# A change to a kernel

A Trainium2 kernel in Tile. Each change is traced through the code before it is run; then its result is given, and at the end why.

## The inputs

From the reference program:

~~~python
D_MODEL = 2048
BATCH = 1
SEQ = 256
DEPTH = 2
GRID_W = 64
CTX_LEN = 256
EPS = 1e-6
NA_HEADS = 16
NA_HEAD_DIM = 128
NA_WIDTH = NA_HEADS * NA_HEAD_DIM
NA_KH = 8
NA_KW = 16
SSD_HEAD_DIM = 64
SSD_WIDTH = D_MODEL
SSD_HEADS = SSD_WIDTH // SSD_HEAD_DIM
SSD_GROUPS = 8
SSD_HPG = SSD_HEADS // SSD_GROUPS
SSD_STATE = 128
SSD_CONV = 5
SSD_CHUNK = 128
SSD_XBC = SSD_WIDTH + 2 * SSD_GROUPS * SSD_STATE
SC_WIDTH = D_MODEL
SC_CONV = 3
MIX_WIDTH = NA_WIDTH + SSD_WIDTH
COL_Q = 0
COL_GATE_A = COL_Q + NA_WIDTH
COL_Z = COL_GATE_A + NA_WIDTH
COL_K = COL_Z + SSD_WIDTH
COL_V = COL_K + NA_WIDTH
COL_XBC = COL_V + NA_WIDTH
COL_DT = COL_XBC + SSD_XBC
EVEN_IN = COL_DT + 2 * SSD_HEADS
ODD_IN = 4 * SC_WIDTH
N_EVEN = (DEPTH + 1) // 2
N_ODD = DEPTH // 2
kernel_name = 'hybrid_natten_ssd_shortconv_dit'
_drawn_inputs = setup_inputs
def setup_inputs(seed: int = 0) -> dict:
    key = jax.random.key(seed)
    ks = jax.random.split(key, 21)
    nrm = jax.random.normal
    dt0 = jnp.exp(jax.random.uniform(ks[11], (N_EVEN, 2, SSD_HEADS), minval=float(np.log(1e-3)), maxval=float(np.log(1e-1))))
    return {
        'x': nrm(ks[0], (BATCH, SEQ, D_MODEL), jnp.float32),
        'c': nrm(ks[1], (BATCH, D_MODEL), jnp.float32),
        'ctx': nrm(ks[2], (BATCH, CTX_LEN, D_MODEL), jnp.float32),
        'c_ctx': nrm(ks[3], (D_MODEL,), jnp.float32),
        'ada_w': nrm(ks[4], (DEPTH, D_MODEL, 3 * D_MODEL), jnp.float32) * (0.5 * D_MODEL ** -0.5),
        'ada_b': nrm(ks[5], (DEPTH, 3 * D_MODEL), jnp.float32) * 0.02,
        'norm_g': 1.0 + 0.05 * nrm(ks[6], (DEPTH, D_MODEL), jnp.float32),
        'na_ssd_w_in': nrm(ks[7], (N_EVEN, D_MODEL, EVEN_IN), jnp.float32) * D_MODEL ** -0.5,
        'ssd_conv_w': nrm(ks[8], (N_EVEN, SSD_CONV, SSD_XBC), jnp.float32) * SSD_CONV ** -0.5,
        'ssd_conv_b': nrm(ks[9], (N_EVEN, SSD_XBC), jnp.float32) * 0.02,
        'ssd_a_log': jnp.log(jax.random.uniform(ks[10], (N_EVEN, 2, SSD_HEADS), minval=1.0, maxval=16.0)),
        'ssd_dt_bias': dt0 + jnp.log(-jnp.expm1(-dt0)),
        'ssd_d': 1.0 + 0.1 * nrm(ks[12], (N_EVEN, SSD_HEADS), jnp.float32),
        'ssd_norm_g': 1.0 + 0.05 * nrm(ks[13], (N_EVEN, SSD_WIDTH), jnp.float32),
        'q_norm_g': 1.0 + 0.05 * nrm(ks[14], (N_EVEN, NA_HEAD_DIM), jnp.float32),
        'k_norm_g': 1.0 + 0.05 * nrm(ks[15], (N_EVEN, NA_HEAD_DIM), jnp.float32),
        'na_rpb': nrm(ks[16], (N_EVEN, NA_HEADS, 2 * NA_KH - 1, 2 * NA_KW - 1), jnp.float32) * 0.1,
        'na_ssd_w_out': nrm(ks[17], (N_EVEN, MIX_WIDTH, D_MODEL), jnp.float32) * MIX_WIDTH ** -0.5,
        'sc_w_in': nrm(ks[18], (N_ODD, D_MODEL, ODD_IN), jnp.float32) * D_MODEL ** -0.5,
        'sc_conv_w': nrm(ks[19], (N_ODD, SC_CONV, SC_WIDTH), jnp.float32) * SC_CONV ** -0.5,
        'sc_w_out': nrm(ks[20], (N_ODD, SC_WIDTH, D_MODEL), jnp.float32) * SC_WIDTH ** -0.5,
    }
def setup_inputs(seed=0):
    import zlib
    import numpy as np
    out = dict(_drawn_inputs(seed))
    spreads = {}
    factors = {'ctx': 3.036,
     'ssd_conv_b': 8.0,
     'ssd_d': 7.602,
     'ssd_norm_g': 4.706,
     'q_norm_g': 8.0,
     'k_norm_g': 8.0,
     'na_rpb': 64.0}
    for name, (base, spread) in spreads.items():
        noise = np.random.default_rng([zlib.crc32(name.encode()), seed]).standard_normal(out[name].shape)
        drawn = base * np.exp(spread * noise) if base else spread * noise
        out[name] = jnp.asarray(drawn.astype(out[name].dtype))
    for name, factor in factors.items():
        out[name] = (out[name] * factor).astype(out[name].dtype)
    return out
~~~

## The kernel

This version passes the check below. Parts that the changes do not touch are left out, as marked.

~~~python
from collections import defaultdict, deque
from contextlib import ExitStack
import concourse.bass as bass
import concourse.tile as tile
from concourse import mybir
from concourse._compat import with_exitstack
F32 = mybir.dt.float32
F32R = mybir.dt.float32r
AF = mybir.ActivationFunctionType
ALU = mybir.AluOpType
AX = mybir.AxisListType
D = 2048
KB = 16
EPS = 1e-6
COL_Q, COL_G, COL_Z, COL_K, COL_V, COL_X = 0, 2048, 4096, 6144, 8192, 10240
COL_B, COL_C, COL_DT = 12288, 13312, 14336
# ... lines 17 to 60 left out
                return n / 1.2 + 3, 190
            if ins[0].dtype == F32R:
                return 9 + 0.434 * n, 190
            return 2 * max(55, n / 1.2) * (0.27 if cols == 32 else 0.52 if cols == 64 else 1) + (80 if cols < 128 else 0), 190
        if e == "DVE":
            if op == "Memset":
                return n * 0.26 + 60, 90
            if op in ("Reciprocal", "TensorReduce"):
                return n * 1.04 + 70, 90
            if len([a for a in ins if self.size(a) >= n]) >= 2 or op == "ISA" or self.psum(ins):
                return n * 1.22 + 70, 90
            return n * 0.6 + 130, 90
        if e == "ACT":
            return n * 0.85 + 150 + (200 if len(outs) > 1 else 0), 100
        if e == "POOL":
            return (n * 186 if n < 70 else n * 2.4) + 150, 60
        return 60, 0
    @staticmethod
    def psum(aps):
        return any(a.tensor.name.startswith("bank") for a in aps)
    def add(self, b):
        i = b.ins
        e, op = self.NAMES[str(i.engine).split(".")[-1]], i.opcode
        ins = [x.bass_ap for x in i.ins if hasattr(x, "bass_ap")]
        outs = [x.bass_ap for x in i.outs if hasattr(x, "bass_ap")]
        ki, ko = [k for a in ins for k in self.keys(a)], [k for a in outs for k in self.keys(a)]
        s = self.t[e]
        for k in ki:
            s = max(s, self.w[k] + 60)
        for k in ko:
            s = max(s, 0.0 if e == "PE" else self.w[k] + 60, self.r[k] + 60)
        if op == "DMACopy":
            n = 4
            for _, c in outs[0].ap:
                n *= c
            self.t[e] = s + 450
            if e == "SP":
                self.dma = max(self.dma, s + 1000) + n / self.RATE
                done = free = self.dma + 1000
            else:
                done = free = max(self.dma, s + 1000) + n / self.RATE + 2500
        else:
            d, lat = self.cost(e, op, i, ins, outs)
            if e == "DVE" and not self.psum(ins + outs) and self.pool[0] <= s < self.pool[1]:
                s = self.pool[1]
            if e == "POOL":
                self.pool = (s, s + d)
            self.t[e] = s + d
            free, done = s + d, s + d + lat
        for k in ki:
            self.r[k] = max(self.r[k], free)
            self.last[k[0]] = max(self.last[k[0]], free)
        for k in ko:
            self.w[k] = done
            self.last[k[0]] = max(self.last[k[0]], done)
        return b
class Task:
    def __init__(self, gen, tmps=0, halves=0, late=0):
        self.gen, self.tmps, self.halves, self.late, self.cond, self.on = gen, tmps, halves, late, None, False
@with_exitstack
def kernel_body(ctx: ExitStack, tc, x, cx, ada0, w0, adaT, w_in, w_out, sc_in, sc_out, rpb, small, const,
                       strict, rows, scr, out):
    nc = tc.nc
    PS = bass.MemoryType.PSUM
    sb = ctx.enter_context(tc.tile_pool(name="sb", bufs=1))
    pj = ctx.enter_context(tc.tile_pool(name="pj", bufs=1, space=PS))
    dr = ctx.enter_context(tc.tile_pool(name="dr", bufs=1, space=bass.MemoryType.DRAM))
    ctx.enter_context(tc.manual_schedule())
    V, S, G, T, DMA = nc.vector, nc.scalar, nc.gpsimd, nc.tensor, nc.sync
    DMA2 = nc.scalar
    plan = Plan()
    E = plan.add
    def st(shape, tag, dt=F32, name=None):
        return sb.tile(list(shape), dt, tag=tag, name=name or tag, bufs=1)
    def drt(shape, name):
        return dr.tile(list(shape), F32, name="dram_" + name)
    GEM = (range(0, 16), range(16, 48), range(48, 64))
    NTMP, NHALF, NRAW, NW = 9, 8, 5, 3
    free_t = [st([128, 512], f"tmp{k}") for k in range(NTMP)]
    free_h = [st([128, 256], f"half{k}") for k in range(NHALF)]
# ... lines 141 to 149 stand in the diff
    xrow.append(st([128, D], "KL", name="x1"))
    more.append(st([128, 1024], "QL", name="rawL"))
    sz, xtm, yi = st([128, 4, 256], "sz"), st([128, 2, 512], "xtm"), st([128, 4, 256], "yi")
    PTs = st([128, 2, 4, 256], "PT")
    PT = [PTs[:, k] for k in range(2)]
    spare = [t.rearrange("p a b -> p (a b)") for t in (PT[0], PT[1])]
    free_r += spare
    once = [t.rearrange("p a b -> p (a b)") for t in (xtm, yi)]
    free_r += once
    spare_names = {t.tensor.name for t in spare + more}
    once_names = {t.tensor.name for t in once}
    def take(pool):
        b = min(pool, key=lambda a: plan.last[a.tensor.name])
        pool[:] = [a for a in pool if a is not b]
        return b
    tmp, half, raw_ = (lambda: take(free_t)), (lambda: take(free_h)), (lambda: take(free_r))
    two = lambda ap: ap.rearrange("p (a b) -> p a b", a=2)
    four = lambda ap: ap.rearrange("p (a b) -> p a b", a=4)
    bits = {}
    def mm(o, l, r, start, stop):
        if start:
            bits[o.tensor.name] = o.shape[0] == 128 and o.shape[-1] == 512
        E(T.matmul(o, l, r, start=start, stop=stop, skip_group_check=True))
    def turn(o, i):
        k = i.shape[0]
        bits[o.tensor.name] = False
        E(T.transpose(o, i, ident if k == 128 else ident[:k, :k]))
    urgent, side, back = [], [], []
    got = set()
    HOR = ((urgent, 4500.0), (side, 2500.0), (back, 1500.0))
    budget = [NTMP, NHALF]
    reserve = [0]
    def spawn(q, gen, tmps=0, halves=0, late=0):
        q.append(Task(gen, tmps, halves, late))
    def cap(task, tmps, halves):
        budget[0] += task.tmps - tmps
        budget[1] += task.halves - halves
        task.tmps, task.halves = tmps, halves
    def begin(task):
        if task.on:
            return True
        if task.tmps > budget[0] or task.halves > budget[1]:
            return False
        budget[0] -= task.tmps
        budget[1] -= task.halves
        task.on = True
        run(None, task)
        return True
    def run(q, task):
        while True:
            try:
                task.cond = next(task.gen)
            except StopIteration:
                cap(task, 0, 0)
                task.cond = "end"
                return
            if task.cond[0] != "cap":
                return
            cap(task, *task.cond[1:])
    def grow(task):
        _, t, h = task.cond
        if t - task.tmps > budget[0] or h - task.halves > budget[1]:
            return False
        cap(task, t, h)
        return True
    def may(task, hor, isurg):
        eng, aps, nb = task.cond
        if eng == "if":
            return aps()
        if eng == "grow":
            return grow(task)
        if nb and len(free_b) < nb + (0 if isurg else reserve[0]):
            return False
        if eng == "DVE":
            lows_try()
        now, t = plan.t["PE"], plan.t["ACT" if eng == "AQ" else eng]
        rdy = plan.ready(aps)
        if eng == "AQ":
            return t <= now + hor and rdy <= t
        if hor < 2000 and nb and sorted(plan.last[b.tensor.name] for b in free_b)[nb - 1] + 3000 > now:
# ... lines 230 to 242 left out
    def pump():
        splits_try()
        again = True
        while again:
            again = False
            for q, hor in HOR[:2] if hold[0] else HOR:
                for task in list(q):
# ... lines 250 to 254 left out
                    if may(task, hor, q is urgent):
# ... lines 256 to 262 left out
    def force(ok, qs=(urgent, side)):
        pump()
        while not ok():
            best = None
            for q in qs:
                for task in list(q):
# ... lines 269 to 282 left out
                    if best is None or when_ < best[0]:
                        best = (when_, q, task)
            if best is None:
                raise RuntimeError("nothing to emit: " + str([(k, t.on, t.cond if t.cond is None else t.cond[0],
# ... lines 287 to 291 left out
            sweep(best[1])
            pump()
    def banks(n):
        force(lambda: len(free_b) >= n)
        return [take(free_b) for _ in range(n)]
    def bank(*full_):
        if not full_:
            return take(free_b)
        b = min(free_b, key=lambda a: (bits.get(a.tensor.name) is not full_[0], plan.last[a.tensor.name]))
        free_b[:] = [a for a in free_b if a is not b]
        return b
    def give(pool, *bs):
        pool.extend(bs)
    W_ = lambda eng, *aps, nb=0: (eng, aps, nb)
    when = lambda f: ("if", f, 0)
    sm = st([128, NSMALL], "small")
    E(DMA2.dma_start(sm[:, :NFIRST], small[:, :NFIRST]))
    cs_ = st([128, NCONST], "const")
    E(DMA2.dma_start(cs_[:, :CFIRST], const[:, :CFIRST]))
    P_ = lambda n: sm[:, _off[n][0]:_off[n][1]]
    C_ = lambda n: cs_[:, _coff[n][0]:_coff[n][1]]
    ident, strip, mask, mid, mhalf = C_("ident"), C_("strip"), C_("mask"), C_("mid"), C_("mhalf")
    U, ONES, L = strip[:, 0:128], strip[:, 128:256], strip[:, 256:384]
    loads, wq = deque(), deque()
    pos = dict(load=0, split=0, use=0)
    RAW, HL = {}, {}
    onload = {}
    later = deque()
    DOTS, WHOLE = (3, 4, 5, 6, 7), ()
    static = [True]
    gate = [False]
    started = [False]
    ngem = [0]
    def issue():
        while (loads or later) and (free_r or (loads and callable(loads[0]))):
            if loads and loads[0] is None:
                if not gate[0]:
                    return
                loads.popleft()
                continue
            if loads and callable(loads[0]):
                loads.popleft()()
                continue
            if later and (not loads or (ngem[0] < loads[0][7] and len(RAW) - ngem[0] >= 5 - loads[0][7])):
                kind, key, w, r0, nb, c0, n = later.popleft()
                ngem[0] += 1
            elif loads:
                kind, key, w, r0, nb, c0, n, _ = loads.popleft()
            else:
                return
            raw = raw_()
            v = raw[:, :nb * n].rearrange("p (b c) -> p b c", b=nb)
            if w is ada0 or w is w0 or w is adaT:
                E(DMA.dma_start(raw, w[r0]))
            else:
                E(DMA.dma_start(v, w[r0:r0 + nb * 128, c0:c0 + n].rearrange("(b p) c -> p b c", p=128)))
            RAW[key] = (raw, v)
    nw = [0]
    room = [2]
    def weight(w, r0, nb, c0, n):
        loads.append(("w", nw[0], w, r0, nb, c0, n, room[0]))
        nw[0] += 1
    lows = deque()
    free_w, in_use = deque(range(NW)), deque()
    def place():
        in_use.append(free_w.popleft())
        return in_use[-1]
    def split():
        k = pos["split"]
        raw, v = RAW.pop(k)
        nb, n = v.shape[1], v.shape[2]
        w = place()
        if n == 64:
            while lows:
                low_part()
            W = WH[w].rearrange("p (b c) -> p b c", b=nb)
            E(S.copy(W[:, :, :64], v))
            E(V.tensor_tensor(out=W[:, :, 64:], in0=v, in1=W[:, :, :64].bitcast(F32), op=ALU.subtract))
            HL[k] = (W, None)
            pos["split"] += 1
# ... lines 372 to 378 stand in the diff
        pos["split"] += 1
    def low_part():
        k, H, Lo, v, raw = lows.popleft()
        E(V.tensor_tensor(out=Lo, in0=v, in1=H.bitcast(F32), op=ALU.subtract))
        HL[k] = (H, Lo)
        give_raw(raw)
        issue()
    def lows_try():
        while lows and not hold[0] and plan.ready([lows[0][1]]) <= max(plan.t["PE"], plan.t["DVE"]) + 200:
            low_part()
    def cast_half(b):
        if not b:
            place()
            pos["split"] += 1
        raw, v = RAW[0]
        E((S.copy, V.tensor_copy)[b](WH[0].rearrange("p (b c) -> p b c", b=2)[:, b], v[:, b]))
    def low_half0(b):
        raw, v = RAW[0]
        H, Lo = (w[0].rearrange("p (b c) -> p b c", b=2) for w in (WH, WL))
        E(V.tensor_tensor(out=Lo[:, b], in0=v[:, b], in1=H[:, b].bitcast(F32), op=ALU.subtract))
        if b:
            RAW.pop(0)
            give_raw(raw)
            issue()
    def splits_try():
        if hold[0] or static[0]:
            return
        lows_try()
        while free_w and pos["split"] in RAW:
            if plan.ready([RAW[pos["split"]][1]]) > max(plan.t["PE"], plan.t["ACT"]) + 300:
                return
            split()
            lows_try()
    def use(ahead=0):
        k = pos["use"] + ahead
        while pos["split"] <= k:
            while pos["split"] not in RAW:
                issue()
                if pos["split"] not in RAW:
                    force(lambda: pos["split"] in RAW, (urgent, side, back))
            split()
        while k not in HL:
            low_part()
        splits_try()
        return HL.pop(k)
    def used():
        pos["use"] += 1
        w = in_use.popleft()
        if w is not None:
            free_w.append(w)
        splits_try()
    def q_ada(j, *parts):
        for part in range(2):
            if parts and part not in parts:
                continue
            for q in range(4):
                if part and j in DOTS:
                    loads.append(("a", ("dot", j, q), ada0, 8 * j + 4 + q, 1, 0, 1024, 2))
                elif j in DOTS and q > 1:
                    loads.append(("a", ("dot", j, 2 + q), ada0, 8 * j + q, 1, 0, 1024, 2))
                else:
                    loads.append(("a", ("ada", j, part, q), ada0, 8 * j + 4 * part + q, 4, 0, 256, 2))
    def q_proj(w, c0, nc_, rows=D):
# ... lines 442 to 449 stand in the diff
            free_r.append(raw)
    def later_loads():
        started[0] = True
        free_r[:] = [a for a in free_r if a.tensor.name not in spare_names]
        for q, blocks in enumerate(GEM):
            for h in range(2):
                for m in blocks:
                    later.append(("g", ("gem", m, h), adaT, 2 * m + h, 1, 0, 1024))
    CX = lambda a: COL_X + a * 512
    CK, CV, CQ, CG = (lambda a: COL_K + a * 512), (lambda a: COL_V + a * 512), (lambda a: a * 512), (lambda a: COL_G + a * 512)
    cpad = st([128, KB, 32], "Btm", name="cpad")
    zero = tmp()
    E(V.memset(zero, 0.0))
    E(V.memset(cpad, 0.0))
    cth = st([128, 32], "cth")
    E(S.activation(cth, sm[:, 0:32], AF.Tanh, scale=0.5))
    E(V.scalar_tensor_tensor(out=cth, in0=cth, scalar=1.0, in1=sm[:, 0:32], op0=ALU.add, op1=ALU.mult))
    csil = st([128, 32], "csil")
    E(V.tensor_scalar(out=csil, in0=cth, scalar1=0.5, scalar2=None, op0=ALU.mult))
    E(V.tensor_copy(cpad[:, :, 0], csil[:, 0:16]))
    E(V.tensor_copy(cpad[:, :, 1], csil[:, 16:32]))
    def w_seg(j, *cs):
        for c in cs:
            weight(w0, 4 * j + (CK, CV, CQ, CX).index(c), 2, 0, 512)
    q_ada(0)
    w_seg(0, CK, CV)
    loads.append(None)
    loads.append(lambda: x_load(2))
    w_seg(0, CQ)
    loads.append(lambda: x_load(3))
    w_seg(0, CX)
    weight(w_in, 0, 2, COL_B, 256)
    q_ada(1)
    NAMES = {j: "KVQXB" if j == 7 else "XVQBK" if j % 2 == 0 else "KVQBX" for j in range(1, 8)}
    def q_w(j, i):
        key = NAMES[j][i]
        if key == "B":
            weight(w_in, j * 256, 2, COL_B, 256)
        else:
            w_seg(j, dict(K=CK, V=CV, Q=CQ, X=CX)[key])
    def q_dot(j, *qs):
        for q in qs:
            if j in DOTS:
                loads.append(("a", ("dot", j, q), ada0, 8 * j + 4 + q, 1, 0, 1024, 2))
    def q_rowsA(j):
        for q in (2, 3, 0, 1)[:4 if j in WHOLE else 2]:
            loads.append(("a", ("dot", j, 2 + q if q > 1 else 6 + q), ada0, 8 * j + q, 1, 0, 1024, 2))
    def q_ada2(j):
        for q in range(0 if j in WHOLE else 2):
            loads.append(("a", ("ada", j, 0, q), ada0, 8 * j + q, 4, 0, 256, 2))
    q_w(1, 0)
    q_w(1, 1)
    for j in range(1, 7):
        q_w(j, 2)
        if j + 1 in DOTS:
            q_ada2(j + 1)
            q_dot(j + 1, 2)
            q_dot(j + 1, 3)
        else:
            q_ada(j + 1)
        q_w(j, 3)
        if j + 1 in DOTS:
            q_rowsA(j + 1)
        q_w(j, 4)
        if j == 3:
            loads.append(lambda: E(DMA.dma_start(sm[:, NFIRST:], small[:, NFIRST:])))
            loads.append(lambda: E(DMA.dma_start(cs_[:, CFIRST:], const[:, CFIRST:])))
        q_w(j + 1, 0)
        q_dot(j + 2, 0)
        q_w(j + 1, 1)
        q_dot(j + 2, 1)
    for i in (2, 3, 4):
        q_w(7, i)
    loads.append(later_loads)
    order = list(range(0, 6)) + list(range(8, 16)) + [6, 7]
    ssd_cols = lambda s: [(w_in, COL_B + s * 256, 256), (w_in, COL_C + s * 256, 256), (w_in, COL_X + s * 512, 512),
                          (w_in, COL_Z + s * 512, 512)]
    q_proj(w_in, CG(0), 512)
    for r0 in (0, 1024):
        weight(w_in, r0, 8, COL_DT, 64)
    for j_ in ssd_cols(0)[1::2]:
        q_proj(*j_)
    for a in range(1, 4):
        qk = [(w_in, CQ(a), 512), (w_in, CK(a), 512)]
        gv = [(w_in, CG(a), 512), (w_in, CV(a), 512)][::-1 if a in () else 1]
        for j_ in qk + gv + ssd_cols(a) if a < 3 else qk + ssd_cols(a) + gv:
            q_proj(*j_)
    for ns in ((0, 512), (1024,), (1536,)):
        for ip in order:
            for c0 in ns:
                room[0] = 1
                weight(w_out, ip * 256, 2, c0, 512)
# ... lines 542 to 614 left out
    def chunk(kb0, kind, ps, first, last, lhs=None):
        H, Lo = use()
        nb = H.shape[1]
        for j in range(nb):
            kb = kb0 + j
            aH, aL = (hH[kb], hL[kb]) if lhs is None else lhs(kb)
# ... lines 621 to 748 left out
        H, Lo = use()
# ... lines 750 to 754 left out
        H, Lo = use()
# ... lines 756 to 814 left out
    def cast(i):
        if pos["split"] <= i:
            assert pos["split"] == i and free_w and i in RAW, (i, pos, list(free_w), sorted(k for k in RAW if type(k) is int))
# ... lines 818 to 830 left out
    def block(j):
# ... lines 832 to 844 left out
        after = defaultdict(list)
# ... lines 846 to 872 left out
        for s_, (key, t) in enumerate(run_):
# ... lines 874 to 882 left out
            if key in "KVX":
                if not first:
                    ps = carry.pop(0)
                elif waiting.get((j, s_)) is not None:
# ... lines 887 to 910 left out
            out_s = s_ < 13 and ps is not None
# ... lines 912 to 932 left out
    def first():
# ... lines 934 to 947 left out
        def high(kb, c):
            if hH[kb] is None:
# ... lines 950 to 957 left out
        def lows_(kb, c):
            if hL[kb] is None:
# ... lines 960 to 1038 left out
        def k_lat(k, term):
            for t in range(2):
                if k == 0 and term == 0:
                    box["K", t] = bank()
                H, Lo = (w[0].rearrange("p (b c) -> p b c", b=2) for w in (WH, WL))
# ... lines 1044 to 1048 left out
        def high_terms(key, t):
# ... lines 1050 to 1052 left out
            H = WH[k_].rearrange("p (b c) -> p b c", b=2)
# ... lines 1054 to 1057 left out
        def low_terms(key, t):
            k_ = "KVQ".index(key)
            Lo = WL[k_].rearrange("p (b c) -> p b c", b=2)
# ... lines 1061 to 1104 left out
        def ctx_high(t, k):
            tt = slice(t * 128, (t + 1) * 128)
            for key in "KV":
                if k == 0:
                    box[key, t] = bank()
                for w in (WH, WL):
                    mm(box[key, t], hH[k][:, tt], w["KV".index(key)].rearrange("p (b c) -> p b c", b=2)[:, k],
                       k == 0 and w is WH, False)
        def ctx_low(t, k):
            tt = slice(t * 128, (t + 1) * 128)
            for key in "KV":
                mm(box[key, t], hL[k][:, tt], WH["KV".index(key)].rearrange("p (b c) -> p b c", b=2)[:, k], False, k == 1)
# ... lines 1117 to 1119 left out
        def free_kv():
            for k in range(3):
# ... lines 1122 to 1124 left out
                if w is not None:
# ... lines 1126 to 1266 left out
    written = set()
# ... lines 1268 to 1365 left out
    def head_gen(a, h):
# ... lines 1367 to 1420 left out
        def of(pt, sl, n):
            if sl is None:
# ... lines 1423 to 1716 left out
    def group_gen(s, gi):
# ... lines 1718 to 1772 left out
        py = bank()
        for b in range(2):
            for c in range(2):
                for hh in range(2):
                    c0 = (2 * gi + b) * 128 + hh * 64
                    mm(py[64 * hh:64 * hh + 64, b * 256 + c * 128:b * 256 + (c + 1) * 128], xtm[:, c, c0:c0 + 64],
# ... lines 1779 to 1855 left out
    for k in range(2):
        W, _ = use()
# ... lines 1858 to 1892 left out
    def mix_gen(ip):
        pair = (2 * ip, 2 * ip + 1)
        yield when(lambda: all(i in written or mH[i] is not None for i in pair) and free_rows[0] > (2 * ip + 1) % 16)
        pair = [i for i in pair if mH[i] is None]
# ... lines 1897 to 1920 left out
    passed = set()
    at = [0]
    def res_gen(k, c0, ps):
        cols = slice(c0, c0 + 512)
# ... lines 1925 to 2097 left out
    for ns in ((0, 512), (1024,), (1536,)):
        pss = [banks(2) for n in ns]
        for ip in range(16):
# ... lines 2101 to 2106 left out
            force(lambda: mH[2 * order[ip] + 1] is not None)
            hold[0] = len(passed) == 3 and ip >= NTAIL
            if hold[0]:
                if ip > NTAIL:
                    continue
                force(lambda: all(mH[2 * order[q] + 1] is not None for q in range(NTAIL, 16)))
# ... lines 2113 to 2137 left out
        if len(ns) == 2:
            force(lambda: attn[0] == 32 and not side)
            x1 += [st([128, D], "KT", name="x1a"), st([128, D], "Vt", name="x1b")]
            for H, Lo in ((KL[:, 0:2], KL[:, 2:4]), (QT, QL), (st([128, 4, 256], "gt", F32R, name="wH5"), st([128, 4, 256], "sz", F32R, name="wL5"))):
                free_w.append(len(WH))
                WH.append(H.rearrange("p a b -> p (a b)"))
                WL.append(Lo.rearrange("p a b -> p (a b)"))
# ... lines 2145 to 2239 left out
    for i in range(4):
        for part, gen in ((1, cg_gen), (2, hv_gen), (3, gg_gen), (0, bg_gen)):
            ps = banks(2)
            kb0 = 0
            if i == 0 and part == 1:
                kb0 = 8
                ws = []
                for t in range(2):
                    for kb in range(8):
# ... lines 2249 to 2253 left out
                        for a_, w_ in ((0, H), (0, Lo), (1, H)):
                            mm(ps[t], h1[kb][a_][:, tt], w_[:, kb % 2], kb == 0 and a_ == 0 and w_ is H, False)
# ... lines 2256 to 2263 left out
    def fin_gen(n, ps):
# ... lines 2265 to 2269 left out
        for t, c0, c1 in ((0, 0, 512), (1, 0, 512)) if n < 3 else LAST:
            o = os_[t]
            c = slice(c0, c1)
# ... lines 2273 to 2277 left out
            E(V.tensor_tensor(out=o[:, c], in0=o[:, c], in1=x1[t][:, n * 512 + c0:n * 512 + c1], op=ALU.add))
            yield W_("SP", o[:, c])
            E(DMA.dma_start(out[t * 128:(t + 1) * 128, n * 512 + c0:n * 512 + c1], o[:, c]))
# ... lines 2281 to 2283 left out
    for n in range(4):
# ... lines 2285 to 2287 left out
        for kb in range(0, KB if n < 3 else KB - 6, 2):
            force(lambda: y2[kb + 1] is not None)
# ... lines 2290 to 2292 left out
    for t, c0, c1 in LAST:
        for q, (H, Lo) in enumerate(ws):
            for b in range(2):
                hl = y2[KB - 6 + 2 * q + b]
                for a_, w_ in ((0, H), (0, Lo), (1, H)):
                    mm(ps[t][:, c0:c1], hl[:, a_, t * 128:(t + 1) * 128], w_[:, b, c0:c1], False, q == 2 and b == 1 and a_ == 1)
# ... lines 2299 to 2302 left out
_INS = ['x', 'cx', 'ada0', 'w0', 'adaT', 'w_in', 'w_out', 'sc_in', 'sc_out', 'rpb', 'small', 'const', 'strict', 'rows', 'scr']
def kernel(**inputs):
# ... lines 2305 to 2336 left out
    w0 = np.stack([f('na_ssd_w_in')[0][j * 256:j * 256 + 256, c:c + 512].reshape(2, 128, 512).transpose(1, 0, 2)
                   for j in range(8) for c in (COL_K, COL_V, COL_Q, COL_X)]).reshape(32, 128, 1024)
    for j in (3, 4, 5, 6, 7):
        for q in range(2):
            c0 = 2048 + j * 256 + q * 128
            ada0[8 * j + 2 + q] = f('ada_w')[0][1024:, c0:c0 + 128].T
        for q in range(4):
            k0, c0 = (q % 2) * 1024, j * 256 + (q // 2) * 128
            ada0[8 * j + 4 + q] = f('ada_w')[0][k0:k0 + 1024, c0:c0 + 128].T
    adaT = np.concatenate([f('ada_w')[0][:, 4096:], f('ada_w')[1]], axis=1).reshape(2, 1024, 64, 128).transpose(2, 0, 3, 1)
    adaT = adaT.reshape(128, 128, 1024)
    arr = {
        'x': f('x')[0], 'cx': f('ctx')[0], 'ada0': ada0, 'w0': w0, 'adaT': adaT, 'w_in': f('na_ssd_w_in')[0],
# ... lines 2350 to 2364 left out
~~~

## The check

Each version is built for the chip and then run in the instruction-level simulator with its race detector on. The run must end, and the outputs must be finite and agree with the reference within bounds. A version can fail by a data race, a semaphore race, a deadlock, NaN or inf, wrong values, a read of memory that it has not written, or a refusal by the build. The simulator fills memory that was never written with NaN and refuses most reads of bytes that still belong to an earlier tile. Tile gives a tile its slot at its first write; tiles of one tag take their slots in the order in which the code first writes them, while other ready work may be reordered; a deadlock over slots is found when the kernel is built. The race detector takes semaphore waits and drains, with what follows from them, as order. Queue order serves between TensorE's matmuls and transposes, except in the row-tile case below; on another engine it does not order a compute instruction's write after an earlier compute instruction's read, whatever the distance. It also counts as data races, when nothing orders them, two engines on one PSUM bank and 32-partition quadrant, reads included; two matmuls from different row tiles of one tiling mode into one bank and quadrant; and two Pool instructions in which different Q7 cores both read or both write the same 16 partitions, the cores being counted from each operand's start partition. A wait on an engine's compute instruction covers its earlier compute instructions. Most reads of SBUF or PSUM bytes last written under another tensor's name are refused, padding included.

## Change 1, to the kernel above

~~~diff
--- before.py
+++ after.py
@@ -141,9 +141,8 @@
     free_b = [pj.tile([128, 512], F32, tag=f"bank{k}", name=f"bank{k}", bufs=1) for k in range(8)]
     free_r = [st([128, 1024], f"raw{k}") for k in range(NRAW)]
     places = [st([128, 2112], f"w{k}", F32R) for k in range(NW)]
-    WH = [t[:, :1024] for t in places]
-    WL = [t[:, 1024:2048] for t in places]
-    shifted = set()
+    WH = [t[:, 16:1040] for t in places]
+    WL = [t[:, 1040:2064] for t in places]
     xrow = [st([128, D], "KT", name="x0")]
     more = [st([128, 1024], "QT", name="rawQ")]
     Vt, gt = st([128, 4, 512], "Vt"), st([128, 4, 256], "gt")
@@ -372,7 +371,7 @@
             give_raw(raw)
             issue()
             return
-        H, Lo = (places[w][:, 16:1040], places[w][:, 1040:2064]) if k in shifted else (WH[w], WL[w])
+        H, Lo = WH[w], WL[w]
         H, Lo = (t[:, :nb * n].rearrange("p (b c) -> p b c", b=nb) for t in (H, Lo))
         E(S.copy(H, v))
         lows.append((k, H, Lo, v, raw))
@@ -442,8 +441,6 @@
         room[0] = 2 if w is w_in and c0 >= COL_K else 1
         nb = 1024 // nc_
         for r0 in range(0, rows, nb * 128):
-            if w is w_in and (COL_G <= c0 < COL_K or COL_C <= c0 < COL_DT):
-                shifted.add(nw[0])
             weight(w, r0, nb, c0, nc_)
     def give_raw(raw):
         if raw.tensor.name not in once_names and not (started[0] and raw.tensor.name in spare_names):
~~~

### Trace

1. Hunk 1: `WH[k]` moves from columns 0:1024 to 16:1040 and `WL[k]` from 1024:2048 to 1040:2064 of `places[k]`, shape [128, 2112] F32R, tags w0 to w2. The set `shifted` goes. Hunk 2: `split()` always takes `WH[w], WL[w]`; the choice by `k in shifted` goes. Hunk 3: `q_proj` no longer records weight numbers. No semaphore, pool tag, PSUM bank or DMA is added, removed or retargeted in the diff.

2. Bounds. Each view is 1040 - 16 = 1024 and 2064 - 1040 = 1024 columns. The last column is 2063, and the tile has 2112. The views meet at 1040 and share no column. Tile sizes stay at 2112 * 4 = 8448 bytes, so no space sum changes.

3. Alignment. The start moves by 16 * 4 = 64 bytes for WH; WL starts at 4160 bytes. Both are multiples of 4. The Trainium skill's SBUF page requires an operand to start at a multiple of its element size, which holds. The same offsets already served the removed branch, for the same S.copy and V.tensor_tensor writes.

4. Do all shapes still rearrange? For 512-column weights nb = 2: `t[:, :1024]` becomes [128, 2, 512]. For 256 columns at 1024 rows per load, nb = 4 and nb * n = 1024. For COL_B through `weight(w_in, 0, 2, COL_B, 256)`, nb * n = 512, within the view. For COL_DT, n = 64 and nb = 8: `WH[w].rearrange("p (b c) -> p b c", b=nb)` is [128, 8, 128], with :64 holding the cast and 64: the remainder, 1024 columns in all. This weight now sits at 16:1040, and its reader takes W from `HL[k]`, the same view.

5. Do writer and reader agree in the first block? `cast_half(0)` and `cast_half(1)` write `WH[0]` halves at 16:528 and 528:1040. `low_half0` writes `WL[0]` halves and reads `WH[0]`. The readers `k_lat`, `high_terms`, `low_terms`, `ctx_high` and `ctx_low` index `WH` and `WL` by list, so they follow the move. No printed reader uses a literal column of `places`. Part of the body of `cast(i)` is left out, as are other lines of the first block.

6. Does a later weight land at a place that it did not use before? Weight numbers in `shifted` were the w_in projections with c0 in COL_G to below COL_K, or COL_C to below COL_DT. The gate 512 columns and z columns are of the first kind. These already wrote 16:1040 and 1040:2064 after neighbours at 0:1024. After the change all weights of slot w use one pair, so the partial overlap of an old WL at 1024:1040 with a new WH vanishes. In the printed lines a slot is returned only by `used()`, which pops `in_use`; the write that follows needs an order against earlier matmul reads, and Tile tracks that by access history whichever columns overlap. No wait is lost.

7. Later slots. `free_w.append(len(WH))` gives 3, 4 and 5, with `WH.append(H.rearrange(...))` of other tiles, independent of `places`. The old branch would have indexed `places[w]`, which has 3 entries; the new code uses `WH[w]`, which covers all six.

8. Could columns 0:16 or 2064:2112 be read without a write? They are unwritten in each place under the new views. Every printed read goes through a WH or WL view, filled by the S.copy and the subtraction before the matmul. No printed read covers the whole tile. If a left-out line kept data in 2048:2112, WL would now reach 2048:2064 from the first weight; no printed line does so.

9. Does `Plan` change the emission? Its `keys` are left out; if they cut a tile by columns, the estimated times can move, and with them the choices of `may` and `splits_try`. For the place tiles those decide order and not which bytes belong to whom: `use()` still calls `split()` and `low_part()` until `k` is in `HL`. The assertion in `cast` needs `free_w` and `i in RAW`, which are not column-dependent, though timing choices precede them. A small doubt stays open.

10. Are names left dangling? The definition of `shifted`, its read in `split()` and its add in `q_proj` all leave together. No other printed line names it.

11. Weighing: the riskiest new access is `WL[w]` at 1040:2064 for every weight, closed by the 2112-column tile and by readers that take the same views. The residual doubt lies in unseen users of the place tiles and in the reordered plan. The forecast is that the check passes.

Verdict before the run: it passes the check (chance of passing: 84 in 100).

### Result

The version passed the check. It also gave the right result on a Trainium2 chip.

## Why change 1 passed

A near version read memory that it had not written, or went out of bounds:

~~~text
RuntimeError: Attempt to read data for sbuf tensor w1_96 (id: 29) accessed memory that's partially uninitialized
~~~

From that version to this one:

~~~diff
--- before.py
+++ after.py
@@ -142,6 +142,6 @@
     free_r = [st([128, 1024], f"raw{k}") for k in range(NRAW)]
     places = [st([128, 2112], f"w{k}", F32R) for k in range(NW)]
-    WH = [t[:, :1024] for t in places]
-    WL = [t[:, 1024:2048] for t in places]
+    WH = [t[:, 16:1040] for t in places]
+    WL = [t[:, 1040:2064] for t in places]
     xrow = [st([128, D], "KT", name="x0")]
     more = [st([128, 1024], "QT", name="rawQ")]
@@ -372,5 +372,5 @@
             issue()
             return
-        H, Lo = (places[w][:, 16:1040], places[w][:, 1040:2064]) if k and w < NW else (WH[w], WL[w])
+        H, Lo = WH[w], WL[w]
         H, Lo = (t[:, :nb * n].rearrange("p (b c) -> p b c", b=nb) for t in (H, Lo))
         E(S.copy(H, v))
~~~

The risk is that a weight is read through a different view from the one it was written through. The first block does not only use the pair left in `HL[k]`. `high_terms`, `low_terms`, `ctx_high` and `ctx_low` index the lists, as in `H = WH[k_].rearrange(...)`, with K, V and Q in places 0, 1 and 2.

`H, Lo = WH[w], WL[w]` keeps this right: `split()` and `low_part()` write the slices that those readers take, columns 16:1040 and 1040:2064 of 2112. Weight 0 goes through `cast_half` and `low_half0`, which index the same lists.

The near version left `WH` at `t[:, :1024]` and, past the `n == 64` branch, shifted the write for every nonzero `k` in a place below `NW`. V, weight 1, would then be written from column 16 in place 1, while `WH[1]` still reads from column 0. Its first 16 columns have no writer. The message names `w1_96` as partially uninitialized, which fits; the reader is likely one of the V matmuls, since the message names no instruction. In `WL[1]`, columns 1024:1040 would have held the end of H, so they were written but wrong (not run).

The parent kernel also had two layouts. Its `shifted` set held only weights queued by `q_proj`, whereas the first block's K, V and Q are queued by `w_seg`. The rule comes from the code and the message: list readers need the view that was filled.

The trace in hindsight. Step 5 decided it: it set the list-indexed readers of the first block against their writers. Step 8 tested columns 0:16, the range behind the near version's message.

Step 4 is false at "256 columns at 1024 rows per load": `nb` is 1024 // 256 = 4, and 4 * 128 is 512 rows. Its view of 1024 columns stands. Step 8 is inexact at "filled by the S.copy": `cast_half(1)` fills the second half of weight 0 with `V.tensor_copy`. The columns filled are the same.

Step 6 rested on a guess at "returned only by `used()`": part of the body of `free_kv` is left out. Step 5 left `cast(i)` open and step 9 left `keys` open. The pass settles both for the simulator's run, and the correct chip result covers the chip run.

To carry over. When the columns of a buffer view move, list each reader that indexes the view list directly beside those that take the pair handed over by the writer, and check that both name the columns written.
